# Two-layer retention and attention backbone with a Strassen output projection

A Trainium2 kernel in Tile, and a series of changes to it. Each change is traced through the code, then its result is given.

The kernel carries 256 latent and 256 context tokens of width 2048 through a retention layer and an attention layer. Operands are split into a high and a low part, the high by ScalarE and the low mostly by VectorE, and TensorE multiplies them in several passes into PSUM. Evacuation, scores and loads are queued as closures in `tasks` and popped by `pump` from the hooks of the running gemm. The retention layer's output projection is a seven-product Strassen scheme: `stage` runs M4/M1, M5/M7, M2/M6 and M3 over four rounds `r` and four quarters `kq`, while `done` folds accumulators into `x1` and `hook` loads later operands into the places that `home` lists. Data dependencies between tiles order the engines, and `tc.issue_after` adds edges that only fix issue order.

## The inputs

The reference program's inputs, by name, type and shape:

~~~text
x: float32 [1, 256, 2048]
c: float32 [1, 2048]
ctx: float32 [1, 256, 2048]
c_ctx: float32 [2048]
norm_gain: float32 [2, 2048]
ada_w: float32 [2, 2048, 6144]
ada_b: float32 [2, 6144]
ret_w_in: float32 [1, 2048, 12288]
ret_decay_logit_fwd: float32 [1, 8]
ret_decay_logit_bwd: float32 [1, 8]
ret_norm_gain: float32 [1, 4096]
ret_w_out: float32 [1, 4096, 2048]
attn_w_in: float32 [1, 2048, 5120]
attn_q_gain: float32 [1, 128]
attn_k_gain: float32 [1, 128]
attn_sink: float32 [1, 16]
attn_w_out: float32 [1, 2048, 2048]
~~~

## The kernel

This version passes the check below. Parts that the changes do not touch are left out, as marked.

~~~python
import math
from contextlib import ExitStack
import numpy as np
import concourse.bass as bass
import concourse.tile as tile
from concourse import mybir
from concourse.masks import make_identity
from concourse._compat import with_exitstack
F32 = mybir.dt.float32
F32R = mybir.dt.float32r
BF16 = mybir.dt.bfloat16
AF = mybir.ActivationFunctionType
ALU = mybir.AluOpType
AX = mybir.AxisListType
PSUM = bass.MemoryType.PSUM
DRAM = bass.MemoryType.DRAM
D = 2048
KB = 16
T = 512
L = 256
H = 8
EPS = 1e-6
LOG2E = 1.4426950408889634
GAP1, GAP2 = 4, 2
ORDER = "q0 g0 q1 g1 q2 g2 q3 g3".split()
PUMP = 2
ADAN = (2, 2, 2)
ASCALE = 128.0 ** -0.5
C_T1, C_T2 = 0, 128
C_EXPN = 256
C_MASK = C_EXPN + 64
C_END = C_MASK + 256
V_C = 0
V_NG = V_C + 32
V_AB = V_NG + 32
V_LGT = V_AB + 96
V_SEL = V_LGT + 16
V_RG = V_SEL + 2
V_SINK = V_RG + 32
V_QG = V_SINK + 16
V_KG = V_QG + 128
V_END = V_KG + 128
@with_exitstack
def backbone(ctx: ExitStack, tc, xT_d, w0_d, wo0_d, w1_d, wo1_d, adaS_d, adaB_d,
             crow_d, vec_d, cst_d, ropeR_d, ropeA_d, out_d, dbg=None):
    nc = tc.nc
    P = 128
    const = ctx.enter_context(tc.tile_pool(name="const", bufs=1))
    strm = ctx.enter_context(tc.tile_pool(name="strm", bufs=1))
    r1 = ctx.enter_context(tc.tile_pool(name="r1", bufs=1))
    ps_acc = ctx.enter_context(tc.tile_pool(name="ps_acc", bufs=5, space=PSUM))
    ps_m = ctx.enter_context(tc.tile_pool(name="ps_m", bufs=3, space=PSUM))
    dram = ctx.enter_context(tc.tile_pool(name="dram", bufs=1, space=DRAM))
    def acc_tile():
        return ps_acc.tile([P, 512], F32, name="acc", tag="acc")
    def m_tile():
        return ps_m.tile([P, 512], F32, name="pm", tag="pm")
    vec = const.tile([P, V_END], F32, name="vec")
    nc.sync.dma_start(out=vec[:, :V_RG], in_=vec_d[:, :V_RG])
    cst = const.tile([P, C_END], F32, name="cst")
    ident = const.tile([P, P], F32, name="ident")
    make_identity(nc, ident)
    ones = const.tile([P, 1], F32, name="ones")
    nc.vector.memset(ones, 1.0)
    two = const.tile([P, 1], F32, name="two")
    nc.vector.memset(two, 2.0)
    sixt = const.tile([P, 1], F32, name="sixt")
    nc.vector.memset(sixt, 1.0 / 16)
    mhalf = const.tile([P, 1], F32, name="mhalf")
    nc.vector.memset(mhalf, -0.5)
    cact = const.tile([P, KB, 2], F32, name="cact")
    sh0 = const.tile([P, KB, 2], F32, name="sh0")
    gs0 = const.tile([P, KB, 2], F32, name="gs0")
    gt0 = const.tile([P, KB, 2], F32, name="gt0")
    sh1 = const.tile([P, KB, 2], F32, name="sh1")
    gs1 = const.tile([P, KB, 2], F32, name="gs1")
    gt1 = const.tile([P, KB, 2], F32, name="gt1")
    gam = const.tile([P, 8, 8], F32, name="gam")
    gam16 = const.tile([P, 8, 8], F32, name="gam16")
    lg2 = const.tile([P, 16], F32, name="lg2")
# ... lines 81 to 83 left out
    hT_h = r1.tile([P, KB, T], F32R, name="hT_h")
    hl = [None] * 8
    def h_l(kb):
        return hl[kb // 2][:, kb % 2, :]
    def h1(kb, s):
        return (hT_h[:, kb, :] if s else h_l(kb)).rearrange("p (a t) -> p a t", a=2)
    def sub(out, a, hi):
        return nc.vector.tensor_tensor(out=out, in0=a, in1=hi.bitcast(F32), op=ALU.subtract)
    def split(hi, lo, src):
        nc.scalar.copy(hi, src)
        return sub(lo, src, hi)
    last_lo, last_hi = [None], [None]
    def load_raw(src):
        t = strm.tile([P, 2, 512], F32, name="wraw", tag="wraw", bufs=3)
        nc.sync.dma_start(out=t, in_=src)
        return t
    def load_w(src):
        return split_w(load_raw(src))
    def split_w(raw):
        wh = strm.tile([P, 2, 512], F32R, name="wh", tag="wh", bufs=3)
        wl = strm.tile([P, 2, 512], F32R, name="wl", tag="wl", bufs=3)
        last_hi[0] = nc.scalar.copy(wh, raw).ins
        last_lo[0] = sub(wl, raw, wh).ins
        return wh, wl
    def mm3(ps, a, b, start, stop, skip=False):
        (ah, al), (bh, bl) = a, b
        nc.tensor.matmul(ps, lhsT=ah, rhs=bh, start=start, stop=False, skip_group_check=skip)
        nc.tensor.matmul(ps, lhsT=ah, rhs=bl, start=False, stop=False, skip_group_check=skip)
        return nc.tensor.matmul(ps, lhsT=al, rhs=bh, start=False, stop=stop, skip_group_check=skip).ins
# ... lines 113 to 175 left out
    def h_mov(kb):
        return hT_h[:, kb, :], h_l(kb)
    def h_stat(kb, t):
        s = slice(t * P, (t + 1) * P)
        return hT_h[:, kb, s], h_l(kb)[:, s]
    def h1_stat(kb, t):
        s = slice(t % 2 * P, (t % 2 + 1) * P)
        h = h1(kb, t // 2)
        return h[:, 0, s], h[:, 1, s]
    def rms_scale(pool, ssq_ps, n, inv_n):
        ms = pool.tile([P, n], F32, name="ms", tag=f"ms{n}", bufs=3)
# ... lines 187 to 193 left out
        rs = pool.tile([P, n], F32, name="rs", tag=f"rs{n}", bufs=3)
        nc.gpsimd.tensor_tensor(out=rs, in0=ms, in1=mhalf.to_broadcast([P, n]), op=ALU.pow)
        return rs
    def rstd_columns(pool, parts, b0, b1, inv_n):
        n = b1 - b0
        sp = m_tile()
        for i, p in enumerate(parts):
            for t in range(n):
                nc.tensor.matmul(sp[:, n * i + t:n * i + t + 1], lhsT=p[:, (b0 + t) * P:(b0 + t + 1) * P],
                                 rhs=ones, start=True, stop=True)
        return rms_scale(pool, [sp[:, n * i:n * i + n] for i in range(len(parts))], n, inv_n)
    def rstd_rows(rs, bp, b0, b1):
        for t in range(b1 - b0):
            nc.tensor.transpose(bp[:, (b0 + t) * P:(b0 + t + 1) * P], rs[:, t:t + 1].to_broadcast([P, P]), ident)
        return bp
    def token_rstd(pool, parts, blocks=(0, 4), between=None):
        b0, b1 = blocks
        rs = rstd_columns(pool, parts, b0, b1, 1.0 / D)
        bp = m_tile()
        if between is not None:
            behind = between()
        with tc.issue_after(behind) if between is not None else ExitStack():
            return rstd_rows(rs, bp, b0, b1)
    def modulate(t, kb, sh, dst, kinds=(0, 1)):
        for s in kinds:
            c = slice(s * L, (s + 1) * L)
            hi, lo = dst(s)
            last_hi[0] = nc.scalar.activation(hi, t[:, c], AF.Identity, bias=sh[:, kb, s:s + 1]).ins
            last = nc.vector.scalar_tensor_tensor(out=lo, in0=t[:, c], scalar=sh[:, kb, s:s + 1],
                                                  in1=hi.bitcast(F32), op0=ALU.add, op1=ALU.subtract)
        return last.ins
    def scaled(t, src, kb, gs, rB, kinds=(0, 1)):
        for s in kinds:
            c = slice(s * L, (s + 1) * L)
            nc.vector.scalar_tensor_tensor(out=t[:, c], in0=src[:, c], scalar=gs[:, kb, s:s + 1],
                                           in1=rB[:, c], op0=ALU.mult, op1=ALU.mult)
    def ada_mod(kind, layer, k0, nk, src, sh, gs, gt, ntk=2):
        b = ab[:, layer, kind, k0:k0 + nk].unsqueeze(2).to_broadcast([P, nk, ntk])
        dst = {0: sh, 1: gs, 2: gt}[kind][:, k0:k0 + nk, 0:ntk]
        nc.vector.tensor_tensor(out=dst, in0=src, in1=b, op=ALU.add)
        if kind == 1:
            g = ng[:, layer, k0:k0 + nk].unsqueeze(2).to_broadcast([P, nk, ntk])
            nc.vector.scalar_tensor_tensor(out=dst, in0=dst, scalar=1.0, in1=g,
                                           op0=ALU.add, op1=ALU.mult)
    tasks, missing = [], set()
    def pump(n=1):
        for _ in range(n):
            if tasks and getattr(tasks[0], "need", None) not in missing:
                tasks.pop(0)()
    uB_d = dram.tile([7, H, P, 2, L], F32, name="uB_d")
    x1_d = dram.tile([KB, P, L], F32, name="x1_d")
    gamT_d = dram.tile([2, 4, H, P], F32, name="gamT_d")
    pb_cm = tc.tile_pool(name="pb", bufs=1, side="right")
    pb = pb_cm.__enter__()
    def wide(tag, name, bufs=1):
        return pb.tile([P, 512], F32, name=name, tag=tag, bufs=bufs)
    xl = vec[:, V_LGT:V_LGT + 16]
    def sm(nm):
        return pb.tile([P, 16], F32, name=nm, tag=nm)
    def decay_exp():
        ax, e = sm("ax"), sm("e")
        nc.vector.tensor_scalar(out=ax, in0=xl, scalar1=-1.0, scalar2=None, op0=ALU.mult)
        nc.vector.tensor_tensor(out=ax, in0=ax, in1=xl, op=ALU.max)
        nc.vector.tensor_scalar(out=ax, in0=ax, scalar1=-LOG2E, scalar2=None, op0=ALU.mult)
        nc.gpsimd.tensor_tensor(out=e, in0=two.to_broadcast([P, 16]), in1=ax, op=ALU.pow)
        return e
# ... lines 260 to 271 left out
    def decay_tables():
        expn = cst[:, C_EXPN:C_EXPN + 64].rearrange("p (a b) -> p a b", a=8)
        for dr in range(2):
            nc.vector.tensor_tensor(
                out=gam16[:, 4 * dr:4 * dr + 4, :], in0=expn[:, 4 * dr:4 * dr + 4, :],
                in1=lg2[:, 8 * dr:8 * dr + 8].unsqueeze(1).to_broadcast([P, 4, 8]), op=ALU.mult)
        nc.gpsimd.tensor_tensor(out=gam.rearrange("p a b -> p (a b)"), in0=two.to_broadcast([P, 64]),
                                in1=gam16.rearrange("p a b -> p (a b)"), op=ALU.pow)
        nc.gpsimd.tensor_tensor(out=gam16.rearrange("p a b -> p (a b)"), in0=gam.rearrange("p a b -> p (a b)"),
                                in1=sixt.to_broadcast([P, 64]), op=ALU.mult)
    with tc.tile_pool(name="pa", bufs=1) as pa:
        x01 = pa.tile([P, 2, T], F32, name="x01")
        xp = [x01] + [r1.tile([P, 2, T], F32, name="xp", tag=f"hl{k}") for k in range(1, 8)]
        ssq2 = pb.tile([P, 2, 512], F32, name="ssq2", tag="ropeR")
        sqb = pb.tile([P, 2, 2, 512], F32, name="sqb", tag="sg")
# ... lines 287 to 291 left out
        ab1 = const.tile([P, KB], F32, name="ab1")
# ... lines 293 to 310 left out
        def after():
            return tc.issue_after(pe[0]) if pe[0] is not None else ExitStack()
        units = [[0], [1]] + [[2 * k, 2 * k + 1] for k in range(1, 8)]
        strips, raws = {}, {}
        def strip_load(u, gs_=range(4)):
            kbs = units[u]
            n, c0 = 256 * len(kbs), 256 * (kbs[0] % 2)
            for g in gs_:
                raws[u, g] = pa.tile([P, 4, 512], F32, name="araw", tag="araw", bufs=7)
                nc.sync.dma_start(out=raws[u, g][:, :, :n], in_=adaS_d[kbs[0] // 2, g][:, :, c0:c0 + n])
        def strip(u, gs_=range(4)):
            n = 256 * len(units[u])
            for g in gs_:
                if g == 0:
                    strips[u] = m_tile()
                raw = raws.pop((u, g))
                with after():
                    for j in range(4):
                        last = nc.tensor.matmul(strips[u][32 * j:32 * j + 32, :n], lhsT=cpad[:, 4 * g + j, :],
                                                rhs=raw[:, j, :n], start=(g == 0), stop=(g == 3))
                pe[0] = last.ins
        evs = {}
        def strip_copy(u):
            n = 256 * len(units[u])
            evs[u] = wide("ue", "ev", 2)
            nc.scalar.copy(evs[u][:, :n], strips.pop(u)[:, :n])
        def strip_turn(u, rB):
            with tc.issue_after(last_lo[0]), tc.issue_after(last_hi[0]):
                return modulation(u, rB)
        def modulation(u, rB):
            kbs, ev = units[u], evs.pop(u)
            nb = len(kbs)
            tp = m_tile()
            with after():
                for b in range(2 * nb):
                    bs = slice(b * P, (b + 1) * P)
# ... lines 347 to 354 left out
            else:
                tv = pb.tile([P, 2, 2, 2], F32, name="tv", tag="tv", bufs=2)
# ... lines 357 to 364 left out
            for kb in kbs:
                ht[kb] = wide("pt", "ht", 2)
                scaled(ht[kb], xp[kb // 2][:, kb % 2, :], kb, gs0, rB)
            if kbs[0] % 2 == 0:
                hl[kbs[0] // 2] = r1.tile([P, 2, T], F32R, name="hl", tag=f"hl{kbs[0] // 2}")
            for kb in kbs:
                last = modulate(ht[kb], kb, sh0,
                                lambda s: (hT_h[:, kb, s * L:(s + 1) * L], h_l(kb)[:, s * L:(s + 1) * L]))
            return last
        qk0 = [acc_tile() for _ in range(4)]
        qk1 = pb.tile([P, 4, 512], F32, name="qk1", tag="sg")
        w = {}
        def part0(kb, passes=range(3)):
            wh, wl = w[0]
            mh, ml = h_mov(kb)
            with after():
                for p in passes:
                    for j in range(4):
                        a_, b_ = ((wh, mh), (wh, ml), (wl, mh))[p]
                        last = nc.tensor.matmul(qk0[j], lhsT=a_[:, kb % 2, j * P:(j + 1) * P], rhs=b_,
                                                start=(kb == 0 and p == 0), stop=(kb == KB - 1 and p == 2))
            pe[0] = last.ins
        def part1(kbs, js_=range(4)):
            wh, wl = w[1]
            for j in js_:
                ps = m_tile() if j in (1, 2) else acc_tile()
                js = slice(j * P, (j + 1) * P)
                with after():
                    for kb in kbs:
                        last = mm3(ps, (wh[:, kb % 2, js], wl[:, kb % 2, js]), h_mov(kb),
# ... lines 395 to 398 left out
                else:
                    last_lo[0] = nc.vector.tensor_tensor(out=qk1[:, j, :], in0=ps, in1=qk1[:, j, :],
                                                         op=ALU.add).ins
        strip_load(0, [0, 1])
        raw0 = load_raw(w0_d[0, 0])
        strip_load(0, [2, 3])
        strip(0, [0, 1])
        def first():
            strip(0, [2, 3])
            return pe[0]
        with after():
            bp = token_rstd(pb, [ssq], between=first)
        w[0] = [strm.tile([P, 2, 512], F32R, name=nm, tag=nm, bufs=3) for nm in ("wh", "wl")]
        nc.scalar.copy(w[0][0], raw0)
        strip_copy(0)
        last = modulation(0, bp)
        with tc.issue_after(last):
            last_lo[0] = sub(w[0][1], raw0, w[0][0]).ins
        rB = wide("aacc0", "rB")
        nc.scalar.copy(rB, bp)
        strip_load(1, [0, 1])
        raw1 = load_raw(w0_d[3, 0])
# ... lines 421 to 427 left out
        strip_copy(1)
        with tc.issue_after(last_lo[0]):
            decay_logs(e)
        part1([0], [0])
        strip_turn(1, rB)
        part1([0], [1, 2, 3])
        part0(1)
# ... lines 435 to 441 left out
        part1([1], [0])
        strip_turn(2, rB)
        part1([1], [1, 2, 3])
        w1n = split_w(raw1)
        for u in range(2, 9):
            a_, b_ = units[u]
            w[0], w[1] = w2, w1n
            if u < 8:
                with tc.issue_after(last_lo[0]), tc.issue_after(last_hi[0]):
                    w2 = split_w(raw0)
            part0(a_)
            if u == 4:
                with tc.issue_after(last_lo[0]):
                    decay_tables()
            if u < 8:
# ... lines 457 to 466 left out
                part0(b_, [0])
                strip_turn(u + 1, rB)
                part0(b_, [1, 2])
            else:
                part0(b_)
            part1([a_, b_])
            if u == 7:
                gp = m_tile()
                with after():
                    pe[0] = nc.tensor.transpose(gp[0:64, 0:P], gam.rearrange("p a b -> p (a b)"), ident).ins
                gT = pb.tile([P, P], F32, name="gT", tag="dd", bufs=2)
                nc.scalar.copy(gT[0:64], gp[0:64, 0:P])
                nc.scalar.dma_start(out=gamT_d.rearrange("d k h t -> (d k h) t"), in_=gT[0:64])
            if u < 8:
                with tc.issue_after(last_lo[0]), tc.issue_after(last_hi[0]):
                    w1n = split_w(raw1)
        if dbg:
            dbg("sh0", sh0), dbg("gs0", gs0)
            dbg("gam", gam)
    r2 = ctx.enter_context(tc.tile_pool(name="r2", bufs=1))
    r2_h = r2.tile([P, 11, T], F32R, name="r2_h")
    r2_l = r2.tile([P, 11, T], F32R, name="r2_l")
    top = {}
    def open_top(name):
        top["cm"] = tc.tile_pool(name=name, bufs=1)
        top["pool"] = top["cm"].__enter__()
    def close_top():
        top["cm"].__exit__(None, None, None)
    def open_slots(name):
        open_top(name)
        top["h"] = top["pool"].tile([P, 5, T], F32R, name=name + "_h")
        top["l"] = top["pool"].tile([P, 5, T], F32R, name=name + "_l")
    def slot_h(s):
        return r2_h[:, s, :] if s < 11 else top["h"][:, s - 11, :]
    def slot_l(s):
        return r2_l[:, s, :] if s < 11 else top["l"][:, s - 11, :]
    open_slots("r2x")
    M1, M4, M3, M6, M7, M2, M5 = range(7)
    R_, T_, h_, H_ = ([(n, i) for i in range(k)] for n, k in (("R", 10), ("T", 5), ("h", 8), ("H", 8)))
    home = {M4: R_[0:8], M1: R_[8:10] + T_[0:5] + H_[7:8], M5: h_, M7: H_[5:7] + R_[2:8],
            M2: R_[0:2] + R_[8:10] + T_[0:4], M6: T_[4:5] + H_[7:8] + R_[2:8], M3: h_}
    units = {}
    def unit(m, u):
        if (m, u) not in units:
# ... lines 511 to 515 left out
            else:
                t = (r1 if n == "H" else top["pool"]).tile([P, 2, T], F32R, name="bop",
# ... lines 518 to 521 left out
    def raw_tile():
        i = ring[ring_n[0] % len(ring)]
        ring_n[0] += 1
        if i is None:
            return strm.tile([P, 2, 512], F32, name="wraw", tag="wraw", bufs=3)
        n, i = i
        return (r1 if n == "H" else top["pool"]).tile([P, 2, 512], F32, name="wraw",
                                                      tag=f"hl{i}" if n == "H" else f"t{i}")
    def prep(m, us):
        raw = raw_tile().rearrange("p h (f t) -> p h f t", f=2)
        nc.sync.dma_start(out=raw[:, :len(us)], in_=uB_d[m, us[0]:us[-1] + 1].rearrange("h p f t -> p h f t"))
        for i, u in enumerate(us):
            b = unit(m, u)
            split(b[:, :, 0:L], b[:, :, L:T], raw[:, i])
    if True:
        ropeR = pb.tile([P, 2, 2, L], F32, name="ropeR")
        nc.sync.dma_start(out=ropeR, in_=ropeR_d)
        def ada_jobs():
            open_top("crow")
            crow = top["pool"].tile([P, 2, D], F32, name="crow")
# ... lines 542 to 544 left out
            for part, (layer, kind) in enumerate([(0, 2), (1, 0), (1, 1), (1, 2)]):
                ntk = 1 if part == 3 else 2
                asum = pb.tile([P, 4, KB, ntk], F32, name="asum", tag=f"asum{ntk}")
                for kb in range(KB):
                    for q in range(4):
                        raw = wide(f"aacc{q % 2}", "abraw") if q < 2 else \
                            top["pool"].tile([P, 512], F32, name="abraw", tag="abraw", bufs=2)
                        nc.sync.dma_start(out=raw, in_=adaB_d[16 * part + kb, q])
                        for t in range(ntk):
                            junk = pb.tile([P, 512], BF16, name="ajunk", tag="ajunk")
# ... lines 555 to 557 left out
                        if (kb, q) != (KB - 1, 3):
                            yield
                sh, gs, gt = (sh0, gs0, gt0) if layer == 0 else (sh1, gs1, gt1)
                nc.vector.tensor_tensor(out=asum[:, 0:2], in0=asum[:, 0:2], in1=asum[:, 2:4], op=ALU.add)
                nc.vector.tensor_tensor(out=asum[:, 0], in0=asum[:, 0], in1=asum[:, 1], op=ALU.add)
# ... lines 563 to 568 left out
        def hook():
            state["n"] += 1
            if state["n"] > 32:
                with tc.issue_after(last_lo[0]):
                    for _ in range(ADAN[(state["n"] - 33) % 24 // 8]):
                        next(jobs, None)
            pump()
        def qk_evac(ps, i, base):
            blk, sl = i % 2, base + i
            cx = slice(L, T)
            split(slot_h(sl)[:, cx], slot_l(sl)[:, cx], ps[:, cx])
            sw = pb.tile([P, L], F32, name="sw", tag="sw", bufs=2)
            nc.scalar.copy(sw[0:64], ps[64:128, 0:L])
            nc.scalar.copy(sw[64:128], ps[0:64, 0:L])
            t1 = pb.tile([P, L], F32, name="t1", tag="t1", bufs=2)
# ... lines 584 to 587 left out
        def v_evac(accs):
            for t in range(4):
                split(slot_h(4 + t)[:, :], slot_l(4 + t)[:, :], accs[t])
        def g_evac(accs):
            sg = pb.tile([P, 4, 512], F32, name="sg", tag="sg")
            for t in range(4):
                nc.scalar.activation(sg[:, t, :], accs[t], AF.Silu)
            return sg
        def p_loc(kb):
            return (10, kb * L) if kb < 2 else (8 + kb - 2, 0)
        def decays(h):
            rows = pb.tile([P, 512], F32, name="rows", tag="rows")
# ... lines 600 to 602 left out
            dd = pb.tile([P, P], F32, name="dd", tag="dd", bufs=2)
# ... lines 604 to 609 left out
        def scores(h, base, kb, rows, dd):
            if True:
# ... lines 612 to 618 left out
                pt = pb.tile([P, T], F32, name="pt", tag="pt", bufs=2)
                o = 0
                if kb >= 2:
                    d2 = pb.tile([P, L], F32, name="d2", tag="d2", bufs=2)
# ... lines 623 to 641 left out
        def output(h, f, sg, ssq, gated):
# ... lines 643 to 649 left out
            sq = ssq if f == 0 else pb.tile([P, T], F32, name="osq", tag="ue", bufs=2)
# ... lines 651 to 657 left out
        def spill(h, f, sg, bp):
            fb = 4 * h + f
            nc.vector.scalar_tensor_tensor(out=sg[:, f, :], in0=sg[:, f, :], scalar=rg[:, fb:fb + 1], in1=bp,
                                           op0=ALU.mult, op1=ALU.mult)
        def parts(h, u, to=None):
            a, b, c, d = (u[:, 2 * k:2 * k + 2, L * t:L * t + L] for k in range(2) for t in range(2))
            for m, x, y, op in ((M4, a, c, ALU.subtract), (M1, a, d, ALU.add), (M6, a, b, ALU.add),
                                (M7, c, d, ALU.add), (M3, b, d, ALU.subtract)):
                ue = pb.tile([P, 2, L], F32, name="ue", tag="ue", bufs=2)
                now = to is not None and m in (M1, M4)
                (nc.vector if now else nc.gpsimd).tensor_tensor(out=ue, in0=x, in1=y, op=op)
                if now:
                    split(to[m][:, :, 0:L], to[m][:, :, L:T], ue)
                else:
                    nc.scalar.dma_start(out=uB_d[m, h], in_=ue)
            for m, x in ((M2, a), (M5, d)):
                nc.scalar.dma_start(out=uB_d[m, h], in_=x)
        def score_tasks(h, base):
            rd = []
            tasks.append(lambda: rd.extend(decays(h)))
            for kb in (2, 3, 0, 1):
                tasks.append(lambda kb=kb: scores(h, base, kb, *rd))
        def output_tasks(h, sg, gated=True):
            st = {}
            def first(f):
                if f == 0:
                    st["ssq"] = pb.tile([P, T], F32, name="ossq", tag="ossq")
                output(h, f, sg, st["ssq"], gated)
            def norm():
                st["rs"] = rstd_columns(pb, [st["ssq"]], 0, 4, 1.0 / 512)
            def last(f):
                if f == 0:
                    st["bp"] = rstd_rows(st["rs"], m_tile(), 0, 4)
                for i in range(2):
                    spill(h, f + i, sg, st["bp"])
                if f and gated:
                    parts(h, sg)
            for f in (0, 2):
                tasks.append(lambda f=f: (first(f), first(f + 1)))
            tasks.append(norm)
            for f in (0, 2):
                tasks.append(lambda f=f: last(f))
        for i in range(4):
            qk_evac(qk0[i], i, 0)
        for i in range(4):
            tasks.append(lambda i=i: qk_evac(qk1[:, i, :], i, 11))
        for h in range(H):
            base = 11 if h == 1 else 0
# ... lines 706 to 709 left out
            else:
                if h < H - 1:
                    sg = g_evac(gemm_ws(w0_d, 3 * h + 2, 8, h_mov, T, hook=hook))
                if h > 1:
                    accs = gemm_ws(w0_d, 3 * h, 8, h_mov, T, hook=hook)
                    while tasks and h == H - 1:
                        pump()
                    for i in range(4):
                        qk_evac(accs[i], i, base)
                score_tasks(h, base)
                v_evac(gemm_ts(w0_d, 3 * h + 1, 8, h_stat, 4, hook=hook))
            while tasks:
                pump()
            if h < H - 1:
                output_tasks(h, sg)
            if h == 1:
                close_top()
        for _ in jobs:
            pass
        sg = pb.tile([P, 4, 512], F32, name="sg", tag="sg")
        output_tasks(H - 1, sg, gated=False)
        for i, u in zip((1, 2, 4, 5, 7), range(2, 7)):
            tasks.insert(i, lambda u=u: prep(M1, [u]))
        for u in range(7):
            tasks.append(lambda u=u: prep(M4, [u]))
            if u < 2:
                tasks.append(lambda u=u: prep(M1, [u]))
        accs = gemm_ws(w0_d, 3 * H - 1, 8, h_mov, T, hook=lambda: pump(3), tail=2)
        for f in range(4):
            z = pb.tile([P, T], F32, name="z", tag="pt", bufs=2)
            nc.scalar.activation(z, accs[f], AF.Silu)
            nc.vector.tensor_tensor(out=sg[:, f, :], in0=sg[:, f, :], in1=z, op=ALU.mult)
        while tasks:
            pump()
        parts(H - 1, sg, {m: unit(m, H - 1) for m in (M1, M4)})
        if dbg:
            dbg("gt0", gt0), dbg("sh1", sh1), dbg("gs1", gs1), dbg("gt1", gt1)
            dbg("uT", uT_d)
    pb_cm.__exit__(None, None, None)
    ring[:] = [None, H_[0], None, H_[1], None, H_[2], H_[3]]
    with tc.tile_pool(name="pc", bufs=1, side="right") as pc:
        x1 = pc.tile([P, KB, T], F32, name="x1")
        ssq = pc.tile([P, T], F32, name="ssq1")
        rB = pc.tile([P, T], F32, name="rB1")
        lat, cx = slice(0, L), slice(L, T)
        tmp = r1.tile([P, 2, 2, L], F32, name="tmp", tag="hl4")
        def quarter(nh, kh, r, kq):
            t = raw_tile()
            nc.sync.dma_start(out=t.rearrange("p a t -> p (a t)"),
                              in_=wo0_d[nh, kh, r, kq].rearrange("p k c -> p (k c)"))
            return t
        def comb(out, a, b, op):
            nc.gpsimd.tensor_tensor(out=out, in0=a, in1=b, op=op)
            return out
        def piece(accs, w, m, kq):
            wh, wl = (x.rearrange("p a (k c) -> p (a k) c", k=2) for x in w)
            for js in ([[0, 1]] if kq < 3 else [[0], [1]]):
                for lo in range(2):
                    for j in js:
                        for k in range(4):
                            b = unit(m, 2 * kq + k // 2)[:, k % 2, :]
                            wk = (wl if lo else wh)[:, k, j * P:(j + 1) * P]
                            if lo:
                                nc.tensor.matmul(accs[j][:, 0:L], lhsT=wk, rhs=b[:, 0:L], start=False,
                                                 stop=(kq == 3 and k == 3))
                            else:
                                nc.tensor.matmul(accs[j], lhsT=wk, rhs=b, start=(kq == 0 and k == 0), stop=False)
        def merged(out, acc, neg=False):
            if neg:
                nc.scalar.activation(out, acc[:, L:T], AF.Copy, scale=-1.0)
                nc.vector.scalar_tensor_tensor(out=out, in0=acc[:, 0:L], scalar=-1.0, in1=out,
                                               op0=ALU.mult, op1=ALU.add)
            else:
                nc.scalar.copy(out, acc[:, L:T])
                nc.vector.tensor_tensor(out=out, in0=acc[:, 0:L], in1=out, op=ALU.add)
        def added(out, acc):
            for c in (lat, cx):
                nc.vector.tensor_tensor(out=out, in0=acc[:, c], in1=out, op=ALU.add)
        def square(kb, c):
            if kb == 0:
                nc.scalar.activation(ssq[:, c], x1[:, kb, c], AF.Square)
            elif kb == KB - 1:
                nc.scalar.activation(rB[:, c], x1[:, kb, c], AF.Square)
            else:
                sq = m_tile()
                nc.scalar.activation(sq[:, c], x1[:, kb, c], AF.Square)
                nc.vector.tensor_tensor(out=ssq[:, c], in0=ssq[:, c], in1=sq[:, c], op=ALU.add)
        def residual(kbs):
            xr = raw_tile()
            nc.sync.dma_start(out=xr, in_=xT_d[:, kbs[0]:kbs[-1] + 1, :])
            for i, kb in enumerate(kbs):
                for s in range(2):
                    c = (lat, cx)[s]
                    nc.vector.scalar_tensor_tensor(out=x1[:, kb, c], in0=x1[:, kb, c], scalar=gt0[:, kb, s:s + 1],
                                                   in1=xr[:, i, c], op0=ALU.mult, op1=ALU.add)
                nc.scalar.dma_start(out=x1_d[kb], in_=x1[:, kb, lat])
                square(kb, lat)
        def stage(ms, weights, done, hook):
            for r in range(4):
                accs = {m: [acc_tile() for _ in range(2)] for m in ms}
                n1, n2 = slice(2 * r, 2 * r + 2), slice(8 + 2 * r, 10 + 2 * r)
                for kq in range(4):
                    for m, w in zip(ms, weights(r, kq)):
                        piece(accs[m], w, m, kq)
                        if kq == 3:
                            done(r, m, accs[m], n1, n2)
                    hook(r, kq)
        def weights1(r, kq):
            b, a = quarter(1, 1, r, kq), quarter(0, 0, r, kq)
            yield split_w(b)
            yield split_w(comb(a, a, b, ALU.add))
        def done1(r, m, accs, n1, n2):
            for j in range(2):
                merged(x1[:, 8 + 2 * r + j, lat if m == M4 else cx], accs[j], neg=(m == M4))
            if m == M1:
                comb(x1[:, n1, lat], x1[:, n2, cx], x1[:, n2, lat], ALU.add)
        def hook1(r, kq):
            if kq == 1:
                prep(M5, [2 * r, 2 * r + 1])
            if (r, kq) == (2, 2):
                prep(M7, [0, 1])
            if r == 3 and kq > 1:
                prep(M7, [2 * kq - 2, 2 * kq - 1])
        def weights2(r, kq):
            a, b, c = quarter(0, 0, r, kq), quarter(0, 1, r, kq), quarter(1, 1, r, kq)
            yield split_w(comb(a, a, b, ALU.add))
            yield split_w(comb(c, b, c, ALU.subtract))
        def done2(r, m, accs, n1, n2):
            if m == M5:
                for j in range(2):
                    merged(x1[:, 2 * r + j, cx], accs[j])
            else:
                for j in range(2):
                    added(x1[:, 2 * r + j, lat], accs[j])
                comb(x1[:, n1, lat], x1[:, n1, lat], x1[:, n1, cx], ALU.subtract)
        def hook2(r, kq):
            if r and kq == 2:
                residual([2 * r - 2, 2 * r - 1])
            if kq == 1:
                prep(M2, [2 * r, 2 * r + 1])
            if (r, kq) == (2, 2):
                prep(M6, [0, 1])
            if (r, kq) == (0, 0):
                prep(M7, [6, 7])
            if r == 3 and kq > 1:
                prep(M6, [2 * kq - 2, 2 * kq - 1])
        def weights3(r, kq):
            a, b, c = quarter(1, 0, r, kq), quarter(1, 1, r, kq), quarter(0, 0, r, kq)
            yield split_w(comb(b, a, b, ALU.add))
            yield split_w(comb(c, a, c, ALU.subtract))
        def done3(r, m, accs, n1, n2):
            if m == M2:
                t = tmp[:, r % 2]
                for j in range(2):
                    merged(t[:, j], accs[j])
                comb(x1[:, n2, lat], x1[:, n2, lat], t, ALU.add)
                nc.vector.tensor_tensor(out=x1[:, n2, cx], in0=x1[:, n2, cx], in1=t, op=ALU.subtract)
            else:
                for j in range(2):
                    added(x1[:, 8 + 2 * r + j, cx], accs[j])
        def hook3(r, kq):
            if (r, kq) == (0, 0):
                prep(M6, [6, 7])
            if kq == 2:
                residual([2 * r + 6, 2 * r + 7])
            if kq == 1:
                prep(M3, [2 * r, 2 * r + 1])
        stage((M4, M1), weights1, done1, hook1)
        stage((M5, M7), weights2, done2, hook2)
        stage((M2, M6), weights3, done3, hook3)
        residual([14, 15])
        bp = token_rstd(pc, [ssq, rB], (0, 2))
        nc.scalar.copy(rB[:, lat], bp[:, lat])
        ring[:] = [None, T_[0], None, T_[1], None, T_[2], T_[3]]
        tmp4 = top["pool"].tile([P, 2, 2, L], F32, name="tmp", tag="t4")
        def weights4(r, kq):
            yield split_w(quarter(0, 0, r, kq))
        def done4(r, m, accs, n1, n2):
            t = tmp4[:, r % 2]
            for j in range(2):
                merged(t[:, j], accs[j])
                for kb in (2 * r + j, 8 + 2 * r + j):
                    nc.vector.scalar_tensor_tensor(out=x1[:, kb, cx], in0=t[:, j], scalar=gt0[:, kb, 1:2],
                                                   in1=x1[:, kb, cx], op0=ALU.mult, op1=ALU.add)
                    square(kb, cx)
        def modulate1(kb, s):
            modulate(x1[:, kb, :], kb, sh1, lambda s: (h1(kb, s)[:, 0], h1(kb, s)[:, 1]), (s,))
        def hook4(r, kq):
            if r == 0:
                return
            n = 4 * (r - 1) + kq
            for kb in range(16 * n // 12, 16 * (n + 1) // 12):
                if kb % 2 == 0:
                    hl[kb // 2] = r1.tile([P, 2, T], F32R, name="hl", tag=f"hl{kb // 2}")
                with tc.issue_after(last_hi[0]), tc.issue_after(last_lo[0]):
                    nc.scalar.activation(x1[:, kb, lat], x1[:, kb, lat], AF.Copy, scale=gs1[:, kb, 0:1])
                    comb(x1[:, kb, lat], x1[:, kb, lat], rB[:, lat], ALU.mult)
                    modulate1(kb, 0)
        stage((M3,), weights4, done4, hook4)
        bp = token_rstd(pc, [ssq, rB], (2, 4))
        def mod1(kb, r):
            scaled(x1[:, kb, :], x1[:, kb, :], kb, gs1, r, (1,))
            modulate1(kb, 1)
        k_acc = [acc_tile() for _ in range(4)]
        w = {}
        def k_part(kp, ts_):
            for t in ts_:
                for k2 in range(2):
                    kb = 2 * kp + k2
                    mm3(k_acc[t], h1_stat(kb, t), (w[kp][0][:, k2, :], w[kp][1][:, k2, :]),
                        start=(kb == 0), stop=(kb == KB - 1))
# ... lines 921 to 923 left out
        for kp in range(8):
            if kp >= 3:
                w[kp] = load_w(w1_d[0, kp])
            for kb in (2 * kp, 2 * kp + 1):
                mod1(kb, bp if kb < 2 else rB)
            if kp == 0:
                nc.scalar.copy(rB[:, cx], bp[:, cx])
            k_part(kp, (2, 3) if kp < 3 else range(4))
        if dbg:
            dbg("x1", x1)
    close_top()
    open_slots("r2z")
    with tc.tile_pool(name="pe", bufs=1, side="right") as pe:
        ropeA = pe.tile([P, 2, 2, P], F32, name="ropeA")
        nc.sync.dma_start(out=ropeA, in_=ropeA_d)
        sgT = pe.tile([P, KB, L], F32, name="sgT")
        nsink = pe.tile([P, 16], F32, name="nsink")
# ... lines 941 to 943 left out
        gtab = [ropeA, pe.tile([P, 2, 2, P], F32, name="ktab")]
        for i in (1, 0):
            tb, gv = gtab[i], gains[i]
            gsw = pe.tile([P, P], F32, name="gsw", tag="nsw", bufs=2)
# ... lines 948 to 954 left out
        def head_norm(ps, gain, tab, dst_h, dst_l):
# ... lines 956 to 958 left out
            ss = pe.tile([P, 4], F32, name="nss", tag="nss", bufs=2)
            nc.vector.reduce_sum(ss, sq, axis=AX.X)
            rs = rms_scale(pe, ss, 4, 1.0 / P)
            t1 = pe.tile([P, 4, P], F32, name="nt1", tag="nt1", bufs=2)
# ... lines 963 to 965 left out
            else:
                sw = pe.tile([P, 4, P], F32, name="nsw", tag="nsw", bufs=2)
# ... lines 968 to 988 left out
        def gate(c):
            accs = gemm_ws2(w1_d, 2 + c, 8, 0, hook=lambda: pump(PUMP))
            for j in range(4):
                z = sgT[:, 4 * c + j, :]
                nc.scalar.copy(z, accs[j][:, L:T])
                nc.vector.tensor_tensor(out=z, in0=accs[j][:, 0:L], in1=z, op=ALU.add)
                nc.scalar.activation(z, z, AF.Silu)
        def queries(c):
            accs = gemm_ts(w1_d, 6 + c, 8, h1_stat, 2, hook=lambda: pump(PUMP))
            for t in range(2):
                s = 8 + 2 * (c % 2) + t
                head_norm(accs[t], gains[0], gtab[0][:, t],
                          slot_h(s)[:, :].rearrange("p (h t) -> p h t", h=4),
                          slot_l(s)[:, :].rearrange("p (h t) -> p h t", h=4))
        def attend(c, t):
            s = 8 + 2 * (c % 2) + t
            st = {}
            def score(j):
                if j == 0:
                    st["prob"] = pe.tile([P, 4, 512], F32, name="prob", tag="prob")
                    for nm_ in ("nm", "sm", "es"):
                        st[nm_] = pe.tile([P, 4], F32, name=nm_, tag=nm_, bufs=2)
# ... lines 1011 to 1017 left out
                mx = pe.tile([P, 1], F32, name="mx", tag="mx", bufs=3)
                nc.vector.reduce_max(mx, sp, axis=AX.X)
                hd = 4 * c + j
                nc.vector.tensor_scalar(out=nm[:, j:j + 1], in0=mx, scalar1=-ASCALE,
                                        scalar2=nsink[:, hd:hd + 1], op0=ALU.mult, op1=ALU.min)
                nc.scalar.activation(st["prob"][:, j, :], sp, AF.Exp, scale=ASCALE, bias=nm[:, j:j + 1],
                                     accum_out=st["sm"][:, j:j + 1])
            def normalise():
# ... lines 1026 to 1031 left out
                for j in range(4):
# ... lines 1033 to 1035 left out
                    else:
                        nc.scalar.activation(prob[:, j, :], prob[:, j, :], AF.Copy, scale=es[:, j:j + 1])
            def turn(kb):
                tp = m_tile()
                for j in range(4):
                    nc.tensor.transpose(tp[:, j * P:(j + 1) * P], st["prob"][:, j, kb * P:(kb + 1) * P], ident)
                split(slot_h(12 + kb)[:, :], slot_l(12 + kb)[:, :], tp)
            def output():
# ... lines 1044 to 1048 left out
                ut = pe.tile([P, 4, P], F32, name="ut", tag="nt1", bufs=2)
# ... lines 1050 to 1054 left out
            for j in range(4):
                tasks.append(lambda j=j: score(j))
            tasks.append(normalise)
            tasks.extend([lambda: None] * GAP1)
            for kb in range(4):
                tasks.append(lambda kb=kb: turn(kb))
            tasks.extend([lambda: None] * GAP2)
            output.need = c
            tasks.append(output)
        missing.update(range(4))
        for ch in ORDER:
# ... lines 1066 to 1073 left out
        for g in range(4):
            accs = gemm_ws2(wo1_d, g, 8, 1, pre=(lambda kp: pump(5 if kp < 6 else 100)) if g == 0 else None,
                            tail=1 if g < 3 else 2)
            for j in range(4):
                kb = 4 * g + j
                if j == 0:
                    if g == 0:
                        xo = pe.tile([P, 4, 512], F32, name="xo", tag="prob").rearrange("p (s j) t -> p s (j t)", s=2)
# ... lines 1082 to 1084 left out
                half = pe.tile([P, 4, P], F32, name="half", tag=("nsw", "nt1")[j % 2], bufs=2).rearrange("p h f -> p (h f)")[:, :L]
                nc.scalar.activation(half, accs[j][:, L:T], AF.Copy, scale=gt1[:, kb, 0:1])
                nc.vector.scalar_tensor_tensor(out=xb, in0=accs[j][:, 0:L], scalar=gt1[:, kb, 0:1],
                                               in1=xb, op0=ALU.mult, op1=ALU.add)
# ... lines 1089 to 1091 left out
def _rope_tables(n2):
    inv = (np.float32(10000.0) ** (-np.arange(n2, dtype=np.float32) / np.float32(n2))).astype(np.float32)
    rows = np.repeat(np.arange(4, dtype=np.float32), 64)
    cols = np.tile(np.arange(64, dtype=np.float32), 4)
    out = []
    for pos in (rows, cols):
        ang = (pos[:, None] * inv[None, :]).astype(np.float32)
        c, s = np.cos(ang).astype(np.float32), np.sin(ang).astype(np.float32)
        out.append((np.concatenate([c, c], 1), np.concatenate([-s, s], 1)))
    return out
def _constants():
# ... lines 1103 to 1119 left out
def _pieces(w, k2=2):
    k, n = w.shape
    return np.ascontiguousarray(
        w.reshape(k // (128 * k2), k2, 128, n // 512, 512).transpose(3, 0, 2, 1, 4))
def _layout(i):
# ... lines 1125 to 1147 left out
    def colform(v):
        return np.ascontiguousarray(v.reshape(-1, 128).T)
    def rep(v):
        return np.repeat(v.reshape(1, -1), 128, 0)
    c2 = np.stack([i["c"][0], i["c_ctx"]], 1).reshape(16, 128, 2).transpose(1, 0, 2).reshape(128, 32)
    a["vec"] = np.ascontiguousarray(np.concatenate([
        c2, colform(i["norm_gain"]), colform(i["ada_b"]),
        rep(i["ret_decay_logit_fwd"]), rep(i["ret_decay_logit_bwd"]),
        np.tile(np.eye(32, 2, dtype=np.float32), (4, 1)), colform(i["ret_norm_gain"]),
# ... lines 1157 to 1159 left out
_ORDER = ["xT", "w0", "wo0", "w1", "wo1", "adaS", "adaB", "crow", "vec", "cst", "ropeR", "ropeA"]
def kernel(**inputs):
# ... lines 1162 to 1166 left out
    args = [nc.dram_tensor(f"in_{k}", arrays[f"in_{k}"].shape, mybir.dt.from_np(arrays[f"in_{k}"].dtype),
                           kind="ExternalInput").ap() for k in _ORDER]
    args.append(nc.dram_tensor("out_T", (16, 128, 256), F32, kind="ExternalOutput").ap())
    with _tile.TileContext(nc) as tc:
        backbone(tc, *args)
    r = _run(nc, [arrays], core_ids=[0])
# ... lines 1173 to 1175 left out
~~~

## The check

Each version is built for the chip and then run in the instruction-level simulator with its race detector on. The run must end, and the outputs must be finite and agree with the reference within bounds. A version can fail by a data race (a PSUM bank conflict among them), a semaphore race, a deadlock, NaN or inf, wrong values, a read of memory that it has not written, or a refusal by the build. The simulator fills memory that was never written with NaN and refuses most reads of bytes that still belong to an earlier tile. Tile gives a tile its slot at its first write; tiles of one tag take their slots in the order in which the code first writes them, while other ready work may be reordered; a deadlock over slots is found when the kernel is built.

## Change 1, to the kernel above

~~~diff
--- before.py
+++ after.py
@@ -728,8 +728,8 @@
             pass
         sg = pb.tile([P, 4, 512], F32, name="sg", tag="sg")
         output_tasks(H - 1, sg, gated=False)
-        for i, u in zip((1, 2, 4, 5, 7), range(2, 7)):
-            tasks.insert(i, lambda u=u: prep(M1, [u]))
+        for u in range(2, 7):
+            tasks.append(lambda u=u: prep(M1, [u]))
         for u in range(7):
             tasks.append(lambda u=u: prep(M4, [u]))
             if u < 2:
~~~

The five `prep(M1, [u])` tasks for units 2 to 6 move from between the last head's output tasks to after them. Two things are to be checked: whether each tile that `raw_tile` and `unit` hand out in the new order is free of readers still to come, and whether all spills into `sg` are issued before the `z` loop multiplies it.

`prep` draws a raw tile, loads it from `uB_d` and consumes it with `split` inside one call, so every reader of a raw tile is traced before the next draw by a `prep`. The preps keep their order among themselves, so `ring_n` gives each the same entry as before. `home` puts M1 units 2 to 6 at T0 to T4, tiles of `top["pool"]`. The R entries go to M4 and to M1 units 0 and 1, and those preps stay behind the output tasks. The rows read belong to heads 2 to 6, whose `parts` tasks were drained in the head loop. The first reader of an M1 unit is `piece` in stage 1, after `while tasks:` has emptied the queue. No tile handed out has a reader outstanding.

`output_tasks` adds five tasks: two with `first`, then `norm`, then two with `last`. With the inserts, the second `last` stood tenth in `tasks`; now it stands fifth. `pump(3)` pops from the front, so two hook calls reach it, and `% 24 // 8` in `hook` counts eight per gemm. All four spills precede the `z` loop.

Verdict: it passes the check.

Result: the version passed the check.

## Change 2, on top of change 1

~~~diff
--- before.py
+++ after.py
@@ -692,8 +692,8 @@
                     spill(h, f + i, sg, st["bp"])
                 if f and gated:
                     parts(h, sg)
-            for f in (0, 2):
-                tasks.append(lambda f=f: (first(f), first(f + 1)))
+            for f in range(4):
+                tasks.append(lambda f=f: first(f))
             tasks.append(norm)
             for f in (0, 2):
                 tasks.append(lambda f=f: last(f))
@@ -828,8 +828,8 @@
                 prep(M5, [2 * r, 2 * r + 1])
             if (r, kq) == (2, 2):
                 prep(M7, [0, 1])
-            if r == 3 and kq > 1:
-                prep(M7, [2 * kq - 2, 2 * kq - 1])
+            if r == 3 and kq:
+                prep(M7, [2 * kq, 2 * kq + 1])
         def weights2(r, kq):
             a, b, c = quarter(0, 0, r, kq), quarter(0, 1, r, kq), quarter(1, 1, r, kq)
             yield split_w(comb(a, a, b, ALU.add))
@@ -838,21 +838,18 @@
             if m == M5:
                 for j in range(2):
                     merged(x1[:, 2 * r + j, cx], accs[j])
+                comb(x1[:, n1, lat], x1[:, n1, lat], x1[:, n1, cx], ALU.subtract)
             else:
                 for j in range(2):
                     added(x1[:, 2 * r + j, lat], accs[j])
-                comb(x1[:, n1, lat], x1[:, n1, lat], x1[:, n1, cx], ALU.subtract)
+                residual([2 * r, 2 * r + 1])
         def hook2(r, kq):
-            if r and kq == 2:
-                residual([2 * r - 2, 2 * r - 1])
             if kq == 1:
                 prep(M2, [2 * r, 2 * r + 1])
             if (r, kq) == (2, 2):
                 prep(M6, [0, 1])
-            if (r, kq) == (0, 0):
-                prep(M7, [6, 7])
-            if r == 3 and kq > 1:
-                prep(M6, [2 * kq - 2, 2 * kq - 1])
+            if r == 3 and kq:
+                prep(M6, [2 * kq, 2 * kq + 1])
         def weights3(r, kq):
             a, b, c = quarter(1, 0, r, kq), quarter(1, 1, r, kq), quarter(0, 0, r, kq)
             yield split_w(comb(b, a, b, ALU.add))
@@ -867,17 +864,13 @@
             else:
                 for j in range(2):
                     added(x1[:, 8 + 2 * r + j, cx], accs[j])
+                residual([8 + 2 * r, 9 + 2 * r])
         def hook3(r, kq):
-            if (r, kq) == (0, 0):
-                prep(M6, [6, 7])
-            if kq == 2:
-                residual([2 * r + 6, 2 * r + 7])
             if kq == 1:
                 prep(M3, [2 * r, 2 * r + 1])
         stage((M4, M1), weights1, done1, hook1)
         stage((M5, M7), weights2, done2, hook2)
         stage((M2, M6), weights3, done3, hook3)
-        residual([14, 15])
         bp = token_rstd(pc, [ssq, rB], (0, 2))
         nc.scalar.copy(rB[:, lat], bp[:, lat])
         ring[:] = [None, T_[0], None, T_[1], None, T_[2], T_[3]]
@@ -901,10 +894,9 @@
             for kb in range(16 * n // 12, 16 * (n + 1) // 12):
                 if kb % 2 == 0:
                     hl[kb // 2] = r1.tile([P, 2, T], F32R, name="hl", tag=f"hl{kb // 2}")
-                with tc.issue_after(last_hi[0]), tc.issue_after(last_lo[0]):
-                    nc.scalar.activation(x1[:, kb, lat], x1[:, kb, lat], AF.Copy, scale=gs1[:, kb, 0:1])
-                    comb(x1[:, kb, lat], x1[:, kb, lat], rB[:, lat], ALU.mult)
-                    modulate1(kb, 0)
+                nc.scalar.activation(x1[:, kb, lat], x1[:, kb, lat], AF.Copy, scale=gs1[:, kb, 0:1])
+                comb(x1[:, kb, lat], x1[:, kb, lat], rB[:, lat], ALU.mult)
+                modulate1(kb, 0)
         stage((M3,), weights4, done4, hook4)
         bp = token_rstd(pc, [ssq, rB], (2, 4))
         def mod1(kb, r):
~~~

Output tasks are split singly, M7 and M6 preps and `residual` calls run earlier, the `comb` subtraction moves to M5, and `hook4` loses its `issue_after`. Two things are to be checked: whether each `prep` writes a home slot only after the earlier unit's last `piece` there, and whether `residual` meets every `x1` block once, after its last stage 2 or 3 accumulation.

`stage` calls `hook(r, kq)` after the pieces of `kq`, and M4's piece reads units `2 * kq` and `2 * kq + 1`, at R entries of the same number. In round 3, their last use, `prep(M7, [2 * kq, 2 * kq + 1])` at `kq` 1 to 3 fills units 2 to 7, which `home` puts at R2 to R7: each time the pair just read. Units 0 and 1 go to H5 and H6, where M4 and M1 hold nothing. M6 follows M7 through R2 to R7 by the same index, and its units 0 and 1 take T4 and H7, finished in stage 1.

In `done2` M5 comes first: `merged` fills `x1[:, n1, cx]`, `comb` subtracts it once, and M7's `added` completes the latent half. `residual` then covers blocks 0 to 7, and after M6 `done3` covers 8 to 15; no other call remains. Both calls follow the round's last `split_w`, so when `residual` draws its raw tile no earlier raw tile has a reader still to come. Block 0 starts `ssq`, and block 15 writes `rB` before `token_rstd`.

The single tasks keep `first` in order. A head then has seven output tasks; for heads 0 to 5 the eight hook calls of the next gate gemm pop them all before `g_evac` draws the one `sg` slot again, and head 6's are popped in head 7's query gemm, before `sg` is drawn for the last head. Losing `issue_after` removes issue edges, not data dependencies.

Verdict: it passes the check.

Result: the version passed the check.

## Change 3, on top of change 2

~~~diff
--- before.py
+++ after.py
@@ -692,8 +692,8 @@
                     spill(h, f + i, sg, st["bp"])
                 if f and gated:
                     parts(h, sg)
-            for f in range(4):
-                tasks.append(lambda f=f: first(f))
+            for f in (0, 2):
+                tasks.append(lambda f=f: (first(f), first(f + 1)))
             tasks.append(norm)
             for f in (0, 2):
                 tasks.append(lambda f=f: last(f))
~~~

The output tasks of a head go back from four single `first(f)` calls to two tasks of two calls each. Two things are to be checked: whether `first` still covers all four `f` in order before `norm` reads `st["ssq"]`, and whether two `output` calls in one task find free slots for the tiles they draw.

The loop `for f in (0, 2)` appends closures that evaluate `(first(f), first(f + 1))` from left to right, so the calls run as 0, 1, 2, 3. `pump` pops from the front, and `norm` is appended after both, so `rstd_columns` is traced when all four have been traced. `first(0)` draws `st["ssq"]` before it calls `output`, and the later three calls are given that same tile. The traced order of writes into `st["ssq"]` and `sg` is fixed by that sequence.

In `output`, `sq` is `ssq` itself for `f == 0` and otherwise an `osq` tile of tag `ue` with `bufs=2`. The first task draws one such tile and the second draws two. `sq` is local and is not returned through `sg` or `st`, so its readers are traced before the call ends; a later draw under `ue` waits only for work already traced. The same draws follow each other in the same order, whatever gemm step stands between them.

A head now has five output tasks, popped ahead of the score tasks appended later. For heads 0 to 5 the next gate gemm makes eight hook calls (`% 24 // 8` in `hook`), and head 6's tasks are popped in head 7's query gemm, so both `last` tasks are traced before the one `sg` slot is drawn again. No slot waits for a closure still in the queue.

Verdict: it passes the check.

Result: the version passed the check.

## Change 4, on top of change 2

~~~diff
--- before.py
+++ after.py
@@ -828,8 +828,8 @@
                 prep(M5, [2 * r, 2 * r + 1])
             if (r, kq) == (2, 2):
                 prep(M7, [0, 1])
-            if r == 3 and kq:
-                prep(M7, [2 * kq, 2 * kq + 1])
+            if r == 3 and kq > 1:
+                prep(M7, [2 * kq - 2, 2 * kq - 1])
         def weights2(r, kq):
             a, b, c = quarter(0, 0, r, kq), quarter(0, 1, r, kq), quarter(1, 1, r, kq)
             yield split_w(comb(a, a, b, ALU.add))
~~~

In `hook1`, the M7 preps of round 3 run at `kq` 2 and 3 with units `2 * kq - 2` and `2 * kq - 1`. Two things are to be checked: whether all eight M7 units are loaded before `piece` reads them in stage 2, and whether each slot of R2 to R7 is overwritten only after the M4 unit there has been read.

`prep(M7, [0, 1])` runs at round 2, `kq` 2. In round 3 the condition `kq > 1` admits `kq` 2 and 3, and the indices give units 2 and 3, then 4 and 5. In the version it starts from, `hook2` prepares only M2 and M6. Units 6 and 7 of M7 are therefore never loaded, yet `piece` at `kq` 3 takes `unit(m, 2 * kq + k // 2)`, which is units 6 and 7, in every round of stage 2.

The overwrites that do happen are in order: R2 and R3 are filled after `kq` 2 and M4 read them last at `kq` 1; R4 and R5 follow one step later. `home` puts M7 units 6 and 7 at R6 and R7, the entries of M4 units 6 and 7, which `prep(M4, [u])` and `parts(H - 1, sg, ...)` wrote.

So the bytes are written and finite, but the M7 product uses M4's operand for one quarter of its contraction. `added` puts that sum into the latent half of blocks 0 to 7, and the output is wrong.

Verdict: it gives wrong values.

Result: the version gave wrong values.

~~~text
output 0 (1, 256, 2048): relative error 4.774e-01 (under 2e-2 is asked for); farthest at (0, 80, 54): -6.850193500518799 for 1.6127796173095703
~~~

## Change 5, on top of change 2

~~~diff
--- before.py
+++ after.py
@@ -894,9 +894,10 @@
             for kb in range(16 * n // 12, 16 * (n + 1) // 12):
                 if kb % 2 == 0:
                     hl[kb // 2] = r1.tile([P, 2, T], F32R, name="hl", tag=f"hl{kb // 2}")
-                nc.scalar.activation(x1[:, kb, lat], x1[:, kb, lat], AF.Copy, scale=gs1[:, kb, 0:1])
-                comb(x1[:, kb, lat], x1[:, kb, lat], rB[:, lat], ALU.mult)
-                modulate1(kb, 0)
+                with tc.issue_after(last_hi[0]), tc.issue_after(last_lo[0]):
+                    nc.scalar.activation(x1[:, kb, lat], x1[:, kb, lat], AF.Copy, scale=gs1[:, kb, 0:1])
+                    comb(x1[:, kb, lat], x1[:, kb, lat], rB[:, lat], ALU.mult)
+                    modulate1(kb, 0)
         stage((M3,), weights4, done4, hook4)
         bp = token_rstd(pc, [ssq, rB], (2, 4))
         def mod1(kb, r):
~~~

The scaling, `comb` and `modulate1` calls in `hook4` are again placed behind `last_hi[0]` and `last_lo[0]` by `tc.issue_after`. Two things are to be checked: whether the instructions held at entry precede the block in the traced order, and whether the added edges close no cycle with the slot waits of `hl`, `wh` and `wl`.

In stage 4, `last_hi[0]` is set by `nc.scalar.copy(wh, raw)` in `split_w` or by the activation in `modulate`; `last_lo[0]` is set by `sub(wl, raw, wh)`. Both arguments of the `with` line are evaluated at entry, so they name instructions already traced: the latest weight split, or the activation of an earlier `kb`. The assignment that `modulate1` makes inside the block takes effect at the next entry at the earliest. The edges bind the block's ScalarE activations to the first and its VectorE instruction to the second; `comb` runs on GpSimd and gets neither.

`hl` is drawn under tags `hl0` to `hl7`. Their earlier holders are raw tiles, `tmp` and operand units of stages 1 to 3, and in stage 4 `ring` names T entries, so their readers are all traced earlier. `wh` and `wl` have `bufs=3`: a split waits for pieces of the split three before it, and those wait for operand units and for accumulators that earlier `done3` and `done4` calls free. None of these waits for a block that comes after the split. Every edge and every slot wait points back in traced order, so no circle can close.

Verdict: it passes the check.

Result: the version passed the check.
